# A change to a kernel

A Trainium2 kernel in Tile. Each change is traced through the code before it is run; then its result is given, and at the end why.

## The inputs

From the reference program:

~~~python
D_MODEL = 2048
BATCH = 1
SEQ = 256
DEPTH = 2
N_MIXERS = 2
N_SSM_LAYERS = (DEPTH + 1) // 2
N_ATTN_LAYERS = DEPTH // 2
SSM_EXPAND = 2
D_INNER = SSM_EXPAND * D_MODEL
SSM_HEAD_DIM = 64
SSM_HEADS = D_INNER // SSM_HEAD_DIM
SSM_GROUPS = 8
SSM_STATE = 128
CONV_WIDTH = 4
CHUNK = 128
CONV_DIM = D_INNER + 2 * SSM_GROUPS * SSM_STATE
IN_PROJ_DIM = D_INNER + CONV_DIM + SSM_HEADS
ATTN_GROUPS = ((128, 1), (512, 4), (2048, 16))
N_ATTN_GROUPS = len(ATTN_GROUPS)
HEADS_PER_GROUP = 16
ATTN_HEAD_DIM = 64
ATTN_WIDTH = HEADS_PER_GROUP * ATTN_HEAD_DIM
QKV_DIM = 3 * N_ATTN_GROUPS * ATTN_WIDTH
D_FF = 4 * D_MODEL
EPS = 1e-5
kernel_name = "hybrid_ssd_dilated_alibi_trunk"
_drawn_inputs = setup_inputs
def setup_inputs(seed: int = 0) -> dict:
    key = jax.random.key(seed)
    ks = jax.random.split(key, 20)
    f32 = jnp.float32
    nS, nA, L = N_SSM_LAYERS, N_ATTN_LAYERS, DEPTH
    def normal(k, shape, scale):
        return jax.random.normal(k, shape, f32) * scale
    x = jax.random.normal(ks[0], (BATCH, SEQ, D_MODEL), f32)
    norm_mix = 1.0 + normal(ks[1], (L, D_MODEL), 0.02)
    norm_mlp = 1.0 + normal(ks[2], (L, D_MODEL), 0.02)
    ssm_w_in = normal(ks[3], (nS, D_MODEL, IN_PROJ_DIM), D_MODEL ** -0.5)
    ssm_conv_w = normal(ks[4], (nS, CONV_WIDTH, CONV_DIM), CONV_WIDTH ** -0.5)
    ssm_conv_b = normal(ks[5], (nS, CONV_DIM), 0.02)
    dt0 = jnp.exp(jax.random.uniform(ks[6], (nS, SSM_HEADS), f32,
                                     math.log(1e-3), math.log(1e-1)))
    ssm_dt_bias = dt0 + jnp.log(-jnp.expm1(-dt0))
    ssm_a_log = jnp.log(jax.random.uniform(ks[7], (nS, SSM_HEADS), f32, 1.0, 16.0))
    ssm_d = 1.0 + normal(ks[8], (nS, SSM_HEADS), 0.02)
    ssm_norm_w = 1.0 + normal(ks[9], (nS, D_INNER), 0.02)
    ssm_w_out = normal(ks[10], (nS, D_INNER, D_MODEL), D_INNER ** -0.5)
    attn_w_qkv = normal(ks[11], (nA, D_MODEL, QKV_DIM), D_MODEL ** -0.5)
    attn_w_o = normal(ks[12], (nA, ATTN_WIDTH, D_MODEL), ATTN_WIDTH ** -0.5)
    mlp_w1 = normal(ks[13], (L, D_MODEL, D_FF), D_MODEL ** -0.5)
    mlp_w2 = normal(ks[14], (L, D_FF, D_MODEL), D_FF ** -0.5)
    final_norm = 1.0 + normal(ks[15], (D_MODEL,), 0.02)
    return {"x": x, "norm_mix": norm_mix, "norm_mlp": norm_mlp,
            "ssm_w_in": ssm_w_in, "ssm_conv_w": ssm_conv_w, "ssm_conv_b": ssm_conv_b,
            "ssm_dt_bias": ssm_dt_bias, "ssm_a_log": ssm_a_log, "ssm_d": ssm_d,
            "ssm_norm_w": ssm_norm_w, "ssm_w_out": ssm_w_out,
            "attn_w_qkv": attn_w_qkv, "attn_w_o": attn_w_o,
            "mlp_w1": mlp_w1, "mlp_w2": mlp_w2, "final_norm": final_norm}
def setup_inputs(seed=0):
    import zlib
    import numpy as np
    out = dict(_drawn_inputs(seed))
    spreads = {}
    factors = {'norm_mlp': 2.763, 'ssm_d': 5.63, 'ssm_norm_w': 3.545, 'final_norm': 2.749}
    for name, (base, spread) in spreads.items():
        noise = np.random.default_rng([zlib.crc32(name.encode()), seed]).standard_normal(out[name].shape)
        drawn = base * np.exp(spread * noise) if base else spread * noise
        out[name] = __import__('jax').numpy.asarray(drawn.astype(out[name].dtype))
    for name, factor in factors.items():
        out[name] = (out[name] * factor).astype(out[name].dtype)
    return out
~~~

## The kernel

This version passes the check below. Parts that the changes do not touch are left out, as marked.

~~~python
import math
from contextlib import ExitStack
import concourse.bass as bass
import concourse.tile as tile
from concourse import mybir
from concourse._compat import with_exitstack
F32 = mybir.dt.float32
F32R = mybir.dt.float32r
AF = mybir.ActivationFunctionType
ALU = mybir.AluOpType
AX = mybir.AxisListType
P = 128
S = 256
NH = S // P
D = 2048
KT = D // P
EPS = 1e-5
G = 8
HG = 8
HD = 64
NHEAD = G * HG
GW = HG * HD
CW = 4
NVEC = 2 * P + NHEAD + 34 + G * 6 * (CW + 1)
AG = 3
AH = 16
NHP = AH // 2
DILATION = (1, 4, 16)
WINDOW = (128, 512, 2048)
FAR = 3.0e38
DFF = 4 * D
FC = 8
LOOKAHEAD = 3
def alibi_slope(g, h):
    n = AG * AH
    return float(2.0 ** (-8.0 * (g * AH + h + 1) / n))
def unit_plan():
    plan = []
    pairs = {3: (0, 1), 5: (2, 3)}
    for g in range(G):
        plan += [("in", g, u) for u in range(6)]
        if g == 0:
            plan.append(("dt",))
        plan += [("in", g, u) for u in range(6, 10)]
        if g in pairs:
            plan += [("out", gg, j) for j in range(4) for gg in pairs[g]]
    for gs in ((4, 5), (6,), (7,)):
        plan += [("out", gg, j) for j in range(4) for gg in gs]
    plan += mlp_plan(0)
    for hp in range(NHP):
        plan += [("qk", hp, u) for u in range(6)] + [("v", hp, u) for u in range(4)]
    plan += [("o", kq, j) for kq in range(2) for j in range(4)]
    plan += mlp_plan(1)
    return plan
CHUNK_ORDER = ("U0 U1 P1 U2 P2 U3 U4 P5 D20 D21 P3 U5 U6 P6 U7 D30 P7 D31 P4").split()
WINOGRAD = {
    "P1": ("wa", 0, 0, True), "P2": ("raw", 1, 0, True), "P5": ("wa", 0, 1, False),
    "P3": ("wb", 1, 1, True), "P6": ("wa", 1, 1, False), "P7": ("wb", 0, 1, False),
    "P4": ("wa", 1, 0, False),
}
def mlp_plan(layer):
    plan = [("w1", layer, 0, u) for u in range(8)]
    for c in range(FC):
        if c + 1 < FC:
            for item in CHUNK_ORDER:
                if item[0] == "U":
                    plan.append(("w1", layer, c + 1, int(item[1])))
                elif item[0] == "P":
                    plan.append(("w2", layer, c, item))
                else:
                    plan.append(("w2", layer, c, int(item[1]), int(item[2])))
        else:
            plan += [("w2", layer, c, j, q) for j in range(4) for q in range(2)]
    return plan
@with_exitstack
def hybrid_trunk_kernel(ctx: ExitStack, tc: tile.TileContext, a: dict, out: bass.AP):
    nc = tc.nc
    const = ctx.enter_context(tc.tile_pool(name="const", bufs=1))
    wts = ctx.enter_context(tc.tile_pool(name="wts", bufs=1))
    work = ctx.enter_context(tc.tile_pool(name="work", bufs=1))
    psum = ctx.enter_context(tc.tile_pool(name="psum", bufs=1, space=bass.MemoryType.PSUM))
    dram = ctx.enter_context(tc.tile_pool(name="dram", bufs=1, space=bass.MemoryType.DRAM))
    def mm_bank(name):
        return psum.tile([P, 512], F32, tag="mm", name=name, bufs=4)
    def sm_bank(name):
        return psum.tile([P, 512], F32, tag="sm", name=name, bufs=4)
    x_res = const.tile([P, NH, D], F32, name="x_res")
    gains = const.tile([P, 4, KT], F32, name="gains")
    ident = const.tile([P, P], F32, name="ident")
    halves = const.tile([P, 32], F32, name="halfpow")
    halfpow = halves[:, :NH]
    nc.gpsimd.memset(halfpow, -0.5)
    nc.scalar.activation(halves[:, NH:2 * NH], halfpow, AF.Square)
    ssq_junk = const.tile([P, 512], F32, name="ssq_junk")
    nc.vector.memset(ssq_junk, 0.0)
    def warm(n):
        ps = sm_bank("warm")
        for _ in range(n):
            nc.tensor.matmul(ps, ssq_junk[:, :P], ssq_junk, start=True, stop=True)
    warm(2)
    plan = unit_plan()
    ready, load, high, low = {}, {}, {}, {}
    mlp_pool, sums_of = [None], {}
    cursor = [0, 0]
    latest = [None]
    def source(u):
        kind = u[0]
        if kind == "in":
            return a["w_in"][u[1] * 10 + u[2]], 2048
        if kind == "dt":
            return a["w_dt"], 2048
        if kind == "out":
            return a["w_out"][u[1] * 4 + u[2]], 2048
        if kind == "qk":
            return a["w_qk"][u[1] * 6 + u[2]], 2048
        if kind == "v":
            return a["w_v"][u[1] * 4 + u[2]], 1536
        if kind == "o":
            return a["w_o"][u[1] * 4 + u[2]], 2048
        if kind == "w1":
            return a["w1"][(u[1] * FC + u[2]) * 8 + u[3]], 2048
        if len(u) == 4:
            q, j = WINOGRAD[u[3]][1:3]
        else:
            j, q = u[3:]
        return a["w2"][((u[1] * FC + u[2]) * 4 + j) * 2 + q], 2048
    def fetch(i, ends=(16,)):
        src, n = source(plan[i])
        product = plan[i][3] if plan[i][0] == "w2" and len(plan[i]) == 4 else None
        where, _, _, begins = WINOGRAD.get(product, ("raw", 0, 0, True))
        if where == "raw":
            raw = wts.tile([P, 2048], F32, tag="raw", name=f"raw{i}", bufs=3)
        elif begins:
            raw = sums_of[where] = mlp_pool[0].tile([P, 2048], F32, tag=where, name=f"{where}{i}", bufs=1)
        else:
            raw = sums_of[where]
        wh = wts.tile([P, 2048], F32R, tag="wh", name=f"wh{i}", bufs=3)
        wl = wts.tile([P, 2048], F32R, tag="wl", name=f"wl{i}", bufs=3)
        ready[i] = (wh, wl)
        for k0, k1 in zip((0, *ends), ends):
            c = slice(k0 * n // 16, k1 * n // 16)
            if begins:
                load[i] = nc.sync.dma_start(raw[:, c], src[:, c]).ins
            else:
                nc.gpsimd.dma_start(raw[:, c], src[:, c], accum_op=ALU.add)
            with ExitStack() as order:
                if plan[i][0] in ("w1", "w2"):
                    order.enter_context(tc.issue_after(high[i - 1]))
                    order.enter_context(tc.issue_after(low[i - 1]))
                if product == "P4":
                    high[i] = nc.scalar.activation(wh[:, c], raw[:, c], AF.Copy, scale=-1.0).ins
                    low[i] = nc.vector.scalar_tensor_tensor(
                        wl[:, c], raw[:, c], -1.0, wh[:, c].bitcast(F32),
                        op0=ALU.mult, op1=ALU.subtract).ins
                else:
                    high[i] = nc.scalar.activation(wh[:, c], raw[:, c], AF.Copy).ins
                    low[i] = nc.vector.tensor_tensor(wl[:, c], raw[:, c], wh[:, c].bitcast(F32),
                                                     ALU.subtract).ins
            yield
    def take(*u):
        i = cursor[0]
        assert plan[i] == u, (plan[i], u)
        cursor[0] += 1
        while cursor[1] < min(len(plan), i + LOOKAHEAD):
            for _ in fetch(cursor[1], (8, 16) if cursor[1] < 6 else (16,)):
                pass
            cursor[1] += 1
        return ready.pop(i)
    def cols_units(us, xs, names, cuts=(), first=False, between=None):
        ws = [take(*u) for u in us]
        banks = [mm_bank(name) for name in names]
        ends = (0, *cuts, KT)
        for k0, k1 in zip(ends, ends[1:]):
            for (wh, wl), ps in zip(ws, banks):
                order = [(kt, part) for kt in range(k0, k1) for part in range(2)]
                if first and k0 == 0 and ps is banks[0]:
                    order[:4] = [(0, 1), (1, 1), (0, 0), (1, 0)]
                for kt, part in order:
                    n = S if part else 2 * S
                    latest[0] = nc.tensor.matmul(
                        ps[:, :n], (wh, wl)[part][:, kt * P:(kt + 1) * P],
                        xs[:, kt, :, :].rearrange("p a t -> p (a t)")[:, :n],
                        start=((kt, part) == order[0] and k0 == 0),
                        stop=((kt, part) == (KT - 1, 1)), skip_group_check=True).ins
                if between is not None and k0 == 0 and ps is banks[0]:
                    between()
        return banks
    def cols_many(us, xs, names, cuts=(12,)):
        banks = cols_units(us[:2], xs, names[:2], cuts, first=True)
        yield from banks
        for u, name in zip(us[2:], names[2:]):
            yield cols_units([u], xs, [name])[0]
    def cols_sum(ps, name):
        cross = work.tile([P, S], F32, tag="cross", name=name + "x", bufs=2)
        nc.scalar.activation(cross, ps[:, S:], AF.Copy)
        tot = work.tile([P, S], F32, tag="tot", name=name + "t", bufs=2)
        nc.vector.tensor_tensor(tot, ps[:, :S], cross, ALU.add)
        return tot
    def rows_unit(banks, us, lhs, k0, nk, n, first, last):
        ws = [take(*u) for u in us]
        kn = nk * len(us)
        for m in range(NH):
            t = slice(m * P, (m + 1) * P)
            for i in range(kn):
                wh, wl = ws[i // nk]
                c = slice((i % nk) * n, (i % nk + 1) * n)
                st, sp = first and i == 0, last and i == kn - 1
                hi, lo = lhs(k0 + i, 0, t), lhs(k0 + i, 1, t)
                nc.tensor.matmul(banks[m][:, :n], hi, wh[:, c], start=st, stop=False)
                nc.tensor.matmul(banks[m][:, :n], hi, wl[:, c], start=False, stop=False)
                latest[0] = nc.tensor.matmul(banks[m][:, :n], lo, wh[:, c], start=False, stop=sp).ins
    def add_residual(banks, j):
        for m in range(NH):
            xc = x_res[:, m, j * 512:(j + 1) * 512]
            nc.vector.tensor_tensor(xc, banks[m], xc, ALU.add)
    def root(dst, ssq, n, name):
        t = work.tile([P, NH], F32, tag="root", name=name, bufs=2)
        k = ssq.shape[-1]
        nc.vector.tensor_scalar(t[:, :k], ssq, 1.0 / n, EPS, ALU.mult, ALU.add)
        nc.gpsimd.tensor_tensor(dst, t[:, :k], halfpow[:, :k], ALU.pow)
    def split_x(xs, kt, src, gain):
        g = gain[:, kt:kt + 1]
        nc.scalar.activation(xs[:, kt, 0, :], src, AF.Copy, scale=g)
        nc.vector.scalar_tensor_tensor(xs[:, kt, 1, :], src, g, xs[:, kt, 0, :].bitcast(F32),
                                       op0=ALU.mult, op1=ALU.subtract)
    def squares(ssq, j):
        for m in range(NH):
            nc.scalar.activation(ssq_junk, x_res[:, m, j * 512:(j + 1) * 512], AF.Square,
                                 accum_out=ssq[:, m, j:j + 1])
    def along_rows(rs, name):
        ps = sm_bank(name + "b")
        for m in range(NH):
            nc.tensor.transpose(ps[:, m * P:(m + 1) * P], rs[:, m:m + 1].to_broadcast([P, P]), ident)
        rb = work.tile([P, S], F32, tag="rb", name=name + "rb", bufs=2)
        nc.scalar.activation(rb, ps[:, :S], AF.Copy)
        return rb
    class Normed:
        def __init__(self, i):
            self.i, self.name = i, f"xn{i}"
            self.xs = None
        def begin(self):
            self.ssq = work.tile([P, NH, 4], F32, tag="ssq", name=self.name + "q", bufs=2)
            self.xs = work.tile([P, KT, 2, S], F32R, tag="xs", name=self.name, bufs=1)
        def chunk(self, j):
            if self.xs is None:
                self.begin()
            for k2 in range(2):
                ps = sm_bank(f"{self.name}p{j}{k2}")
                for q in range(2):
                    kt = 4 * j + 2 * k2 + q
                    for m in range(NH):
                        nc.tensor.transpose(ps[:, q * S + m * P:q * S + (m + 1) * P],
                                            x_res[:, m, kt * P:(kt + 1) * P], ident)
                for q in range(2):
                    split_x(self.xs, 4 * j + 2 * k2 + q, ps[:, q * S:(q + 1) * S], gains[:, self.i])
            squares(self.ssq, j)
            if j == 3:
                self.factors()
        def factors(self, tot=None):
            name = self.name
            if tot is None:
                tot = work.tile([P, NH], F32, tag="ssqt", name=name + "s", bufs=2)
                nc.vector.tensor_reduce(tot, self.ssq, AX.X, ALU.add)
            self.rs = work.tile([P, NH], F32, tag="rs", name=name + "r", bufs=2)
            root(self.rs, tot, D, name + "rt")
            self.rb = along_rows(self.rs, name)
    def step_on(nx, j):
        if nx is not None:
            with tc.high_priority():
                nx.chunk(j)
    def ssm(nx):
        sp = ctx_ssm.enter_context(tc.tile_pool(name="ssm", bufs=1))
        n0 = Normed(0)
        n0.begin()
        xs = n0.xs
        loads = [fetch(0, (1, 4, 8, 12, 16)), fetch(1, (4, 8, 12, 16)), fetch(2, (4, 8, 12, 16))]
        cursor[1] = 3
        at = 0
        xt = []
        for j in range(4):
            n = KT if j == 0 else 0
            t = sp.tile([P, n + (8 if j else 4) * S], F32, tag="y3t", name=f"xt0_{j}", bufs=4)
# ... lines 283 to 297 left out
        vecs = sp.tile([P, -(-NVEC // 16) * 16], F32, name="vecs")[:, :NVEC]
# ... lines 299 to 304 left out
        sums = sp.tile([P, 4 * S], F32, tag="ab", name="xsq", bufs=1)
# ... lines 306 to 314 left out
        for i in range(2):
            t = sp.tile([P, S + 16], F32, name=f"upad{i}")[:, :S + 3]
            nc.gpsimd.memset(t[:, :3], 0.0)
            upad.append(t)
        sm = {}
        def steps():
            ps = cols_units([("dt",)], xs, ["dt"])[0]
            tot = cols_sum(ps, "dt")
            raw = sp.tile([P, P], F32, tag="dtraw", name="dtraw")
# ... lines 324 to 328 left out
            e = sp.tile([P, P], F32, name="dte")
            nc.vector.scalar_tensor_tensor(e, raw, -1.0, raw, op0=ALU.mult, op1=ALU.max)
            nc.scalar.activation(e, e, AF.Exp, scale=-1.0)
            den = sp.tile([P, P], F32, name="dtden")
# ... lines 333 to 336 left out
            s2 = sp.tile([P, P], F32, name="dts2")
# ... lines 338 to 352 left out
            dta = sp.tile([P, 2, NH, NHEAD], F32, name="dta")
# ... lines 354 to 358 left out
            acs = sp.tile([P, NH, NHEAD], F32, name="acs")
# ... lines 360 to 364 left out
            scratch = dram.tile([NH, NHEAD * P], F32, name="acs_rows")
# ... lines 366 to 368 left out
            dec = sp.tile([P, NHEAD], F32, name="dec")
# ... lines 370 to 372 left out
            eacs = sp.tile([P, NHEAD], F32, name="eacs")
# ... lines 374 to 376 left out
        def conv_tile(g, u, ps, tot=None):
# ... lines 378 to 383 left out
            acc = sp.tile([P, S], F32, tag="acc", name=name + "a", bufs=2)
# ... lines 385 to 388 left out
            o = sp.tile([P, S], F32, tag="conv", name=name + "o", bufs=7)
            nc.scalar.activation(o, acc, AF.Silu, bias=cw[:, 4:5])
            return o
        def split(src, n, tag, name):
            t = sp.tile([P, 2, n], F32R, tag=tag, name=name, bufs=2 if n == P else 1)
            nc.scalar.activation(t[:, 0], src, AF.Copy)
            nc.vector.tensor_tensor(t[:, 1], src, t[:, 0].bitcast(F32), ALU.subtract)
            return t
        def cross(ps, lhs, rhs):
            nc.tensor.matmul(ps, lhs[:, 0], rhs[:, 0], start=True, stop=False)
            nc.tensor.matmul(ps, lhs[:, 0], rhs[:, 1], start=False, stop=False)
            nc.tensor.matmul(ps, lhs[:, 1], rhs[:, 0], start=False, stop=True)
        def group(g, before):
# ... lines 402 to 436 left out
            for m in range(NH):
                z = sp.tile([P, GW], F32, tag="z", name=f"zs{g}_{m}", bufs=2)
                nc.scalar.activation(z, banks[m], AF.Silu, scale=n0.rs[:, m:m + 1])
                zs.append(z)
            ab = sp.tile([P, NH, HG, P], F32, tag="ab", name=f"ab{g}", bufs=1)
# ... lines 442 to 446 left out
            def bc(v):
                return v.unsqueeze(2).to_broadcast([P, HG, HD])
            def heads(t):
                return t.rearrange("p (h d) -> p h d", h=HG)
# ... lines 451 to 455 left out
            cb = sp.tile([P, NH, P], F32, tag="cb", name=f"cbm{g}", bufs=1)
# ... lines 457 to 471 left out
            for m in range(NH):
# ... lines 473 to 475 left out
                t = sp.tile([P, GW], F32, tag="xdt", name=f"xdt{g}_{m}", bufs=2)
                nc.vector.tensor_tensor(heads(t), heads(ps), bc(sm["dt"][:, m, hs]), ALU.mult)
                xdt.append(t)
                t = sp.tile([P, GW], F32, tag="xd", name=f"xd{g}_{m}", bufs=2)
                nc.vector.tensor_tensor(heads(t), heads(ps), bc(dskip[:, hs]), ALU.mult)
                xd.append(t)
                if m == 0:
                    t = sp.tile([P, GW], F32, tag="yo", name=f"xdd{g}", bufs=1)
# ... lines 484 to 494 left out
            for m in range(NH):
# ... lines 496 to 504 left out
                if m == 1:
                    ps = sm_bank(f"yo{g}")
                    cross(ps, cs, state)
                    yo = sp.tile([P, GW], F32, tag="yo", name=f"yos{g}", bufs=1)
# ... lines 509 to 511 left out
                sq = sp.tile([P, 1], F32, tag="sq", name=f"sq{g}_{m}", bufs=2)
                nc.scalar.activation(ssq_junk, y, AF.Square, accum_out=sq)
                rq = sp.tile([P, 1], F32, tag="rq", name=f"rq{g}_{m}", bufs=2)
# ... lines 515 to 518 left out
            y3t = sp.tile([P, 4, 2, S], F32R, tag="y3t", name=f"y3t{g}", bufs=4)
# ... lines 520 to 534 left out
            y3[g] = y3t
        def project(gs, nxt=None, before=None):
            for j in range(4):
                banks = [mm_bank(f"wo{gs[0]}_{j}_{m}") for m in range(NH)]
                for g in gs:
                    lhs = lambda k, part, t, g=g: y3[g][:, k, part, t]
                    rows_unit(banks, [("out", g, j)], lhs, 0, 4, 512, g == gs[0], g == gs[-1])
                add_residual(banks, j)
                step_on(nxt, j)
                if before is not None and j in (0, 3):
                    next(before, None)
        before = None
# ... lines 547 to 554 left out
        project((4, 5), before=before)
        project((6,))
        project((7,), nx)
    def attention(xn, nx):
        ap = ctx_att.enter_context(tc.tile_pool(name="att", bufs=1))
        dist = ap.tile([P, 3, AG, P], F32, name="dist")
        nc.scalar.dma_start(dist, a["dist"])
        xs, rs, rb = xn.xs, xn.rs, xn.rb
        lhs_x = lambda k, part, t: xs[:, k, part, t]
        oT = ap.tile([P, NHP, 2, S], F32R, name="oT")
        def probs(hp, hl, qb, qa, ka, kl):
            nm = f"{hp}_{hl}_{qb}"
            nk = (qb + 1) * P
            sc = ap.tile([P, AG, S], F32, tag="sc", name="sc" + nm, bufs=4)
# ... lines 569 to 578 left out
            mx = ap.tile([P, 1], F32, tag="mx", name="mx" + nm, bufs=2)
            nc.vector.tensor_reduce(mx, sc[:, :, :nk], AX.XY, ALU.max, negate=True)
            den = ap.tile([P, 1], F32, tag="den", name="den" + nm, bufs=2)
            nc.scalar.activation(sc[:, :, :nk], sc[:, :, :nk], AF.Exp, bias=mx, accum_out=den)
            rden = ap.tile([P, 1], F32, tag="rden", name="rden" + nm, bufs=2)
# ... lines 584 to 586 left out
        def pair(hp):
# ... lines 588 to 594 left out
            for u, ps in enumerate(made):
                tot = cols_sum(ps, names[u])
                t = ap.tile([P, S], F32, tag="qk", name=names[u] + "s", bufs=2)
# ... lines 598 to 600 left out
                for hl in range(2):
                    own = slice(hl * HD, (hl + 1) * HD)
                    far = slice((1 - hl) * HD, (2 - hl) * HD)
                    if u < AG:
                        both = ap.tile([P, S], F32R, tag="qa", name=f"qa{hp}_{g}_{hl}", bufs=9)
# ... lines 606 to 608 left out
                    else:
                        both = ap.tile([P, S], F32R, tag="ka", name=f"ka{hp}_{g}_{hl}", bufs=9)
                        nc.scalar.activation(both[own], t[own], AF.Copy)
                        nc.scalar.activation(both[far], both[own], AF.Copy)
                        low = ap.tile([P, S], F32R, tag="kl", name=f"kl{hp}_{g}_{hl}", bufs=9)
# ... lines 614 to 620 left out
            for m in range(NH):
                v = ap.tile([P, 384], F32, tag="v", name=f"vs{hp}_{m}", bufs=4)
# ... lines 623 to 625 left out
            for hl in range(2):
                sc = [probs(hp, hl, qb, qa, ka, kl) for qb in range(NH)]
                pT = ap.tile([P, AG, 3, P], F32, tag="pT", name=f"pT{hp}_{hl}", bufs=2)
# ... lines 629 to 640 left out
            for g in range(AG):
                for b in range(NH):
                    for hl in range(2):
                        hr = slice(hl * HD, (hl + 1) * HD)
                        nc.tensor.matmul(ps[hr, b * P:S], vs[b][:, g * P + hl * HD:g * P + (hl + 1) * HD],
                                         pTs[hl][:, g, 2 * b:2 + b, :].rearrange("p i k -> p (i k)"),
                                         start=(g == 0 and b == 0), stop=(g == AG - 1 and b == NH - 1),
                                         skip_group_check=True)
            nc.scalar.activation(oT[:, hp, 0, :], ps[:, :S], AF.Copy)
            nc.vector.tensor_tensor(oT[:, hp, 1, :], ps[:, :S], oT[:, hp, 0, :].bitcast(F32),
                                    ALU.subtract)
        for hp in range(NHP):
            pair(hp)
        lhs_o = lambda k, part, t: oT[:, k, part, t]
        for kq in range(2):
            for j in range(4):
                banks = [mm_bank(f"o{kq}_{j}_{m}") for m in range(NH)]
                rows_unit(banks, [("o", kq, j)], lhs_o, 4 * kq, 4, 512, True, True)
                add_residual(banks, j)
                if kq == 1:
                    step_on(nx, j)
    def mlp(layer, pool, xn, done):
        xs, rs, rb = xn.xs, xn.rs, xn.rb
        mlp_pool[0] = pool
        def in_order(make):
            with tc.issue_after(latest[0]):
                return make()
        def chunk(c):
            act = pool.tile([P, 8, 2, S], F32R, tag="act", name=f"act{layer}_{c}", bufs=2)
            r = pool.tile([P, 8, S], F32, tag="r", name=f"r{layer}_{c}", bufs=1)
            return act, r
        def evacuate(c, u, ps, act, r):
            name = f"h{layer}_{c}_{u}"
            tot = cols_sum(ps, name)
            t = r[:, u]
            nc.vector.scalar_tensor_tensor(t, tot, 0.0, rb, op0=ALU.max, op1=ALU.mult)
            nc.scalar.activation(t, t, AF.Square)
            nc.scalar.activation(act[:, u, 0, :], t, AF.Copy)
            nc.vector.tensor_tensor(act[:, u, 1, :], t, act[:, u, 0, :].bitcast(F32), ALU.subtract)
        def combine(c, r):
            t1, t2 = slice(0, P), slice(P, S)
            a11, a12, a21, a22 = r[:, :4, t1], r[:, 4:, t1], r[:, :4, t2], r[:, 4:, t2]
            s = [pool.tile([P, 4, P], F32, tag="s", name=f"s{layer}_{c}_{k}", bufs=2) for k in range(2)]
            parts = {}
            def split(k, t):
                parts[k] = pool.tile([P, 4, 2, P], F32R, tag=f"s{k}", name=f"sp{layer}_{c}_{k}", bufs=1)
                nc.scalar.activation(parts[k][:, :, 0], t, AF.Copy)
                nc.vector.tensor_tensor(parts[k][:, :, 1], t, parts[k][:, :, 0].bitcast(F32), ALU.subtract)
            nc.vector.tensor_tensor(s[0], a21, a22, ALU.subtract)
            split(1, s[0])
            nc.vector.scalar_tensor_tensor(s[1], s[0], -1.0, a11, op0=ALU.mult, op1=ALU.subtract)
            split(2, s[1])
            s4 = pool.tile([P, 4, P], F32, tag="s", name=f"s{layer}_{c}_3", bufs=2)
            nc.vector.scalar_tensor_tensor(s4, a12, -1.0, s[1], op0=ALU.mult, op1=ALU.subtract)
            split(4, s4)
            s3 = pool.tile([P, 4, P], F32, tag="s", name=f"s{layer}_{c}_2", bufs=2)
            nc.vector.tensor_tensor(s3, a11, a21, ALU.add)
            split(3, s3)
            return parts
        def product(c, item, ps, lhs, first):
            wh, wl = take("w2", layer, c, item)
            with tc.issue_after(latest[0]):
                for i in range(4):
                    n = slice(i * 512, (i + 1) * 512)
                    for part, w in ((0, wh), (0, wl), (1, wh)):
                        latest[0] = nc.tensor.matmul(
                            ps, lhs(i, part), w[:, n], start=(first and i == 0 and part == 0 and w is wh),
                            stop=(i == 3 and part == 1), skip_group_check=True).ins
        def put(m, j, ps, op):
            xc = x_res[:, m, j * 512:(j + 1) * 512]
            nc.vector.tensor_tensor(xc, xc, ps, op)
        act, r = chunk(0)
        us, names = [("w1", layer, 0, u) for u in range(8)], [f"h{layer}_0_{u}" for u in range(8)]
        for u, ps in enumerate(cols_many(us, xs, names)):
            evacuate(0, u, ps, act, r)
        for c in range(FC - 1):
            parts = combine(c, r)
            act_next, r_next = chunk(c + 1)
            banks = {}
            def half(k0, t):
                return lambda i, part: act[:, k0 + i, part, t]
            t1, t2 = slice(0, P), slice(P, S)
            of = {"P1": half(0, t1), "P2": half(4, t1), "P4": half(4, t2)}
            for k, item in ((1, "P5"), (2, "P6"), (3, "P7"), (4, "P3")):
                of[item] = lambda i, part, k=k: parts[k][:, i, part]
            lhs = lambda k, part, t: act[:, k, part, t]
            for item in CHUNK_ORDER:
                if item[0] == "U":
                    u = int(item[1])
                    ps = in_order(lambda: cols_units([("w1", layer, c + 1, u)], xs,
                                                     [f"h{layer}_{c + 1}_{u}"], first=(u == 0))[0])
                    evacuate(c + 1, u, ps, act_next, r_next)
                elif item[0] == "D":
                    j, q = int(item[1]), int(item[2])
                    if q == 0:
                        banks[j] = [mm_bank(f"d{layer}_{c}_{j}_{m}") for m in range(NH)]
                    in_order(lambda: rows_unit(banks[j], [("w2", layer, c, j, q)], lhs, 4 * q, 4, 512,
                                               q == 0, q == 1))
                    if q == 1:
                        add_residual(banks[j], j)
                else:
                    where = {"P1": "x", "P6": "x", "P7": "x", "P4": "x", "P5": "w", "P3": "w",
                             "P2": "z"}[item]
                    first = where not in banks
                    if first:
                        banks[where] = sm_bank(f"p{where}{layer}_{c}")
                    product(c, item, banks[where], of[item], first)
                    for m, j, op in {"P1": [(0, 0, ALU.add)], "P2": [(0, 0, ALU.add)],
                                     "P5": [(1, 1, ALU.add)], "P3": [(0, 1, ALU.subtract)],
                                     "P6": [(0, 1, ALU.subtract)], "P7": [(1, 1, ALU.add)],
                                     "P4": [(1, 0, ALU.subtract)]}[item]:
                        put(m, j, banks[where], op)
            act, r = act_next, r_next
        c = FC - 1
        lhs = lambda k, part, t: act[:, k, part, t]
        for j in range(4):
            banks = [mm_bank(f"d{layer}_{c}_{j}_{m}") for m in range(NH)]
            us = [("w2", layer, c, j, q) for q in range(2)]
            if j == 3:
                rows_unit(banks, us, lhs, 0, 4, 512, True, True)
            else:
                for q in range(2):
                    rows_unit(banks, us[q:q + 1], lhs, 4 * q, 4, 512, q == 0, q == 1)
            add_residual(banks, j)
            done(j)
    n1, n2, n3 = Normed(1), Normed(2), Normed(3)
    with ExitStack() as ctx_ssm:
        ssm(n1)
    with tc.tile_pool(name="mlp0", bufs=1) as pool:
        mlp(0, pool, n1, lambda j: step_on(n2, j))
    with ExitStack() as ctx_att:
        attention(n2, n3)
    with tc.tile_pool(name="mlp1", bufs=1) as pool:
        fin = []
        ssq = pool.tile([P, NH, 4], F32, name="fssq")
        mean = pool.tile([P, NH, 28], F32, name="fmean")[:, :, :2]
        xf = x_res
        def gained(j):
            if j == 0:
                fin.append(pool.tile([P, D], F32, tag="wb", name="fin", bufs=1))
                nc.scalar.dma_start(fin[0], a["final_norm"].to_broadcast([P, D]))
            c = slice(j * 512, (j + 1) * 512)
            for m in range(NH):
                nc.scalar.activation(ssq_junk, x_res[:, m, c], AF.Square, accum_out=ssq[:, m, j:j + 1])
                eng = nc.vector if j == 3 else nc.gpsimd
                eng.tensor_tensor(xf[:, m, c], x_res[:, m, c], fin[0][:, c], ALU.mult)
            if j == 2:
                nc.vector.tensor_reduce(mean[:, :, 0], ssq[:, :, :3], AX.X, ALU.add)
                nc.vector.tensor_scalar(mean[:, :, 0], mean[:, :, 0], 1.0 / D, EPS, ALU.mult, ALU.add)
        mlp(1, pool, n3, gained)
        assert cursor[0] == len(plan)
        for m in range(NH):
            ms = mean[:, m, 1:2]
            nc.vector.tensor_scalar(ms, ssq[:, m, 3:4], 1.0 / D, mean[:, m, 0:1], ALU.mult, ALU.add)
            rs = pool.tile([P, 1], F32, name=f"frs{m}")
            nc.gpsimd.tensor_tensor(rs, ms, halfpow[:, :1], ALU.pow)
# ... lines 797 to 803 left out
def _layout(inputs):
# ... lines 805 to 807 left out
    def cols(w):
        k, n = w.shape
        t = w.reshape(k // P, P, n // P, P).transpose(2, 1, 0, 3)
        return t.reshape(n // P, P, k)
    def rows(w, nk, n):
        k, m = w.shape
        t = w.reshape(k // (P * nk), nk, P, m // n, n).transpose(0, 3, 2, 1, 4)
        return t.reshape(k // (P * nk), m // n, P, nk * n)
# ... lines 816 to 827 left out
    order = []
# ... lines 829 to 835 left out
    w1 = np.stack([cols(f["mlp_w1"][l]) for l in range(2)])
    w2 = np.stack([rows(f["mlp_w2"][l], 4, 512).reshape(FC, 2, 4, P, 2048).transpose(0, 2, 1, 3, 4)
                   for l in range(2)])
# ... lines 839 to 851 left out
    return {
# ... lines 853 to 867 left out
        "w_o": cc(w_o.reshape(8, P, 2048)),
        "w1": cc(w1.reshape(-1, P, 2048)),
        "w2": cc(w2.reshape(-1, P, 2048)),
    }
def kernel(**inputs):
    import concourse.bacc as bacc
    from concourse.bass_utils import run_bass_kernel_spmd
    arrays = _layout(inputs)
    nc = bacc.Bacc("TRN2", target_bir_lowering=False, num_devices=1)
    aps = {k: nc.dram_tensor("in_" + k, v.shape, F32, kind="ExternalInput").ap() for k, v in arrays.items()}
    out = nc.dram_tensor("out_0", (S, D), F32, kind="ExternalOutput").ap()
    with tile.TileContext(nc, schedule_with_timeline_sim=True) as tc:
        hybrid_trunk_kernel(tc, aps, out)
    r = run_bass_kernel_spmd(nc, [{"in_" + k: v for k, v in arrays.items()}], core_ids=[0])
    return r.results[0]["out_0"].reshape(1, S, D)
~~~

## The check

Each version is built for the chip and then run in the instruction-level simulator with its race detector on. The run must end, and the outputs must be finite and agree with the reference within bounds. A version can fail by a data race, a semaphore race, a deadlock, NaN or inf, wrong values, a read of memory that it has not written, or a refusal by the build. The simulator fills memory that was never written with NaN and refuses most reads of bytes that still belong to an earlier tile. Tile gives a tile its slot at its first write; tiles of one tag take their slots in the order in which the code first writes them, while other ready work may be reordered; a deadlock over slots is found when the kernel is built. The race detector takes semaphore waits and drains, with what follows from them, as order. Queue order serves between TensorE's matmuls and transposes, except in the row-tile case below; on another engine it does not order a compute instruction's write after an earlier compute instruction's read, whatever the distance. It also counts as data races, when nothing orders them, two engines on one PSUM bank and 32-partition quadrant, reads included; two matmuls from different row tiles of one tiling mode into one bank and quadrant; and two Pool instructions in which different Q7 cores both read or both write the same 16 partitions, the cores being counted from each operand's start partition. A wait on an engine's compute instruction covers its earlier compute instructions. Most reads of SBUF or PSUM bytes last written under another tensor's name are refused, padding included.

## Change 1, to the kernel above

~~~diff
--- before.py
+++ after.py
@@ -30,7 +30,6 @@
 FAR = 3.0e38
 DFF = 4 * D
 FC = 8
-LOOKAHEAD = 3
 def alibi_slope(g, h):
     n = AG * AH
     return float(2.0 ** (-8.0 * (g * AH + h + 1) / n))
@@ -52,11 +51,10 @@
     plan += [("o", kq, j) for kq in range(2) for j in range(4)]
     plan += mlp_plan(1)
     return plan
-CHUNK_ORDER = ("U0 U1 P1 U2 P2 U3 U4 P5 D20 D21 P3 U5 U6 P6 U7 D30 P7 D31 P4").split()
-WINOGRAD = {
-    "P1": ("wa", 0, 0, True), "P2": ("raw", 1, 0, True), "P5": ("wa", 0, 1, False),
-    "P3": ("wb", 1, 1, True), "P6": ("wa", 1, 1, False), "P7": ("wb", 0, 1, False),
-    "P4": ("wa", 1, 0, False),
+CHUNK_ORDER = ("1a U0 1b U1 5a U2 5b 3a U3 3b U4 6a U5 6b 7a U6 7b 2a 4a U7 2b 4b").split()
+PRODUCTS = {
+    "1": ("A", 0, 0, "load"), "5": ("A", 0, 1, "add"), "6": ("A", 1, 1, "add"), "4": ("A", 1, 0, "sum"),
+    "3": ("B", 1, 1, "load"), "7": ("B", 0, 1, "add"), "2": ("raw", 1, 0, "load"),
 }
 def mlp_plan(layer):
     plan = [("w1", layer, 0, u) for u in range(8)]
@@ -65,10 +63,8 @@
             for item in CHUNK_ORDER:
                 if item[0] == "U":
                     plan.append(("w1", layer, c + 1, int(item[1])))
-                elif item[0] == "P":
+                else:
                     plan.append(("w2", layer, c, item))
-                else:
-                    plan.append(("w2", layer, c, int(item[1]), int(item[2])))
         else:
             plan += [("w2", layer, c, j, q) for j in range(4) for q in range(2)]
     return plan
@@ -80,10 +76,24 @@
     work = ctx.enter_context(tc.tile_pool(name="work", bufs=1))
     psum = ctx.enter_context(tc.tile_pool(name="psum", bufs=1, space=bass.MemoryType.PSUM))
     dram = ctx.enter_context(tc.tile_pool(name="dram", bufs=1, space=bass.MemoryType.DRAM))
+    class Slots:
+        def __init__(self, n):
+            self.order, self.user = list(range(n)), {}
+        def peek(self, among):
+            return next(k for k in self.order if k in among)
+        def use(self, k, i=None):
+            self.order.remove(k)
+            self.order.append(k)
+            self.user[k] = i
+            return k
+    banks_of, raws, splits = Slots(8), Slots(3), Slots(4)
+    def bank(name, among):
+        k = banks_of.use(banks_of.peek(among))
+        return psum.tile([P, 512], F32, tag=f"b{k}", name=name, bufs=1)
     def mm_bank(name):
-        return psum.tile([P, 512], F32, tag="mm", name=name, bufs=4)
+        return bank(name, range(4))
     def sm_bank(name):
-        return psum.tile([P, 512], F32, tag="sm", name=name, bufs=4)
+        return bank(name, range(4, 8))
     x_res = const.tile([P, NH, D], F32, name="x_res")
     gains = const.tile([P, 4, KT], F32, name="gains")
     ident = const.tile([P, P], F32, name="ident")
@@ -120,34 +130,49 @@
         if kind == "w1":
             return a["w1"][(u[1] * FC + u[2]) * 8 + u[3]], 2048
         if len(u) == 4:
-            q, j = WINOGRAD[u[3]][1:3]
+            q, j = PRODUCTS[u[3][0]][1:3]
+            j += 2 * (u[3][1] == "b")
         else:
             j, q = u[3:]
         return a["w2"][((u[1] * FC + u[2]) * 4 + j) * 2 + q], 2048
+    def chunked(i):
+        return plan[i][0] == "w1" and plan[i][2] > 0 or plan[i][0] == "w2" and len(plan[i]) == 4
+    def split_slot(i):
+        return splits.peek(range(4 if chunked(i) else 3))
     def fetch(i, ends=(16,)):
         src, n = source(plan[i])
-        product = plan[i][3] if plan[i][0] == "w2" and len(plan[i]) == 4 else None
-        where, _, _, begins = WINOGRAD.get(product, ("raw", 0, 0, True))
+        item = plan[i][3] if plan[i][0] == "w2" and len(plan[i]) == 4 else None
+        where, _, _, how = PRODUCTS[item[0]] if item else ("raw", 0, 0, "load")
         if where == "raw":
-            raw = wts.tile([P, 2048], F32, tag="raw", name=f"raw{i}", bufs=3)
-        elif begins:
-            raw = sums_of[where] = mlp_pool[0].tile([P, 2048], F32, tag=where, name=f"{where}{i}", bufs=1)
+            k = raws.use(raws.peek(range(2 if chunked(i) else 3)))
+            raw = wts.tile([P, 2048], F32, tag=f"raw{k}", name=f"raw{i}", bufs=1)
+        elif how == "load":
+            if where + item[1] == "Aa":
+                pool, tag = wts, f"raw{raws.use(2)}"
+            else:
+                pool, tag = mlp_pool[0], where + item[1]
+            raw = pool.tile([P, 2048], F32, tag=tag, name=f"{where}{item[1]}{i}", bufs=1)
         else:
-            raw = sums_of[where]
-        wh = wts.tile([P, 2048], F32R, tag="wh", name=f"wh{i}", bufs=3)
-        wl = wts.tile([P, 2048], F32R, tag="wl", name=f"wl{i}", bufs=3)
+            raw = sums_of[where + item[1]]
+        if item:
+            sums_of[where + item[1]] = raw
+        k = splits.use(split_slot(i), i)
+        pool = wts if k < 3 else mlp_pool[0]
+        wh = pool.tile([P, 2048], F32R, tag=f"wh{k}", name=f"wh{i}", bufs=1)
+        wl = pool.tile([P, 2048], F32R, tag=f"wl{k}", name=f"wl{i}", bufs=1)
         ready[i] = (wh, wl)
         for k0, k1 in zip((0, *ends), ends):
             c = slice(k0 * n // 16, k1 * n // 16)
-            if begins:
+            if how == "load":
                 load[i] = nc.sync.dma_start(raw[:, c], src[:, c]).ins
-            else:
+            elif how == "add":
                 nc.gpsimd.dma_start(raw[:, c], src[:, c], accum_op=ALU.add)
             with ExitStack() as order:
                 if plan[i][0] in ("w1", "w2"):
                     order.enter_context(tc.issue_after(high[i - 1]))
                     order.enter_context(tc.issue_after(low[i - 1]))
-                if product == "P4":
+                if how == "sum":
+                    nc.vector.tensor_tensor(raw[:, c], raw[:, c], sums_of["raw" + item[1]][:, c], ALU.add)
                     high[i] = nc.scalar.activation(wh[:, c], raw[:, c], AF.Copy, scale=-1.0).ins
                     low[i] = nc.vector.scalar_tensor_tensor(
                         wl[:, c], raw[:, c], -1.0, wh[:, c].bitcast(F32),
@@ -161,14 +186,14 @@
         i = cursor[0]
         assert plan[i] == u, (plan[i], u)
         cursor[0] += 1
-        while cursor[1] < min(len(plan), i + LOOKAHEAD):
+        while cursor[1] < len(plan) and splits.user.get(split_slot(cursor[1]), -1) < i:
             for _ in fetch(cursor[1], (8, 16) if cursor[1] < 6 else (16,)):
                 pass
             cursor[1] += 1
         return ready.pop(i)
-    def cols_units(us, xs, names, cuts=(), first=False, between=None):
+    def cols_units(us, xs, names, cuts=(), first=False, between=None, made=None):
         ws = [take(*u) for u in us]
-        banks = [mm_bank(name) for name in names]
+        banks = made or [mm_bank(name) for name in names]
         ends = (0, *cuts, KT)
         for k0, k1 in zip(ends, ends[1:]):
             for (wh, wl), ps in zip(ws, banks):
@@ -662,41 +687,57 @@
     def mlp(layer, pool, xn, done):
         xs, rs, rb = xn.xs, xn.rs, xn.rb
         mlp_pool[0] = pool
+        left, right = slice(0, P), slice(P, S)
         def in_order(make):
             with tc.issue_after(latest[0]):
                 return make()
-        def chunk(c):
-            act = pool.tile([P, 8, 2, S], F32R, tag="act", name=f"act{layer}_{c}", bufs=2)
-            r = pool.tile([P, 8, S], F32, tag="r", name=f"r{layer}_{c}", bufs=1)
-            return act, r
-        def evacuate(c, u, ps, act, r):
-            name = f"h{layer}_{c}_{u}"
-            tot = cols_sum(ps, name)
-            t = r[:, u]
-            nc.vector.scalar_tensor_tensor(t, tot, 0.0, rb, op0=ALU.max, op1=ALU.mult)
-            nc.scalar.activation(t, t, AF.Square)
-            nc.scalar.activation(act[:, u, 0, :], t, AF.Copy)
-            nc.vector.tensor_tensor(act[:, u, 1, :], t, act[:, u, 0, :].bitcast(F32), ALU.subtract)
-        def combine(c, r):
-            t1, t2 = slice(0, P), slice(P, S)
-            a11, a12, a21, a22 = r[:, :4, t1], r[:, 4:, t1], r[:, :4, t2], r[:, 4:, t2]
-            s = [pool.tile([P, 4, P], F32, tag="s", name=f"s{layer}_{c}_{k}", bufs=2) for k in range(2)]
-            parts = {}
-            def split(k, t):
-                parts[k] = pool.tile([P, 4, 2, P], F32R, tag=f"s{k}", name=f"sp{layer}_{c}_{k}", bufs=1)
-                nc.scalar.activation(parts[k][:, :, 0], t, AF.Copy)
-                nc.vector.tensor_tensor(parts[k][:, :, 1], t, parts[k][:, :, 0].bitcast(F32), ALU.subtract)
-            nc.vector.tensor_tensor(s[0], a21, a22, ALU.subtract)
-            split(1, s[0])
-            nc.vector.scalar_tensor_tensor(s[1], s[0], -1.0, a11, op0=ALU.mult, op1=ALU.subtract)
-            split(2, s[1])
-            s4 = pool.tile([P, 4, P], F32, tag="s", name=f"s{layer}_{c}_3", bufs=2)
-            nc.vector.scalar_tensor_tensor(s4, a12, -1.0, s[1], op0=ALU.mult, op1=ALU.subtract)
-            split(4, s4)
-            s3 = pool.tile([P, 4, P], F32, tag="s", name=f"s{layer}_{c}_2", bufs=2)
-            nc.vector.tensor_tensor(s3, a11, a21, ALU.add)
-            split(3, s3)
-            return parts
+        class Chunk:
+            def __init__(self, c):
+                name = f"{layer}_{c}"
+                self.c = c
+                self.a1 = [pool.tile([P, 4, 2, P], F32R, tag="a1", name="a1" + name, bufs=2)]
+                self.a2 = pool.tile([P, 4, 2, S], F32R, tag="a2", name="a2" + name, bufs=2)
+                self.r = pool.tile([P, 8, S], F32, tag="r", name="r" + name, bufs=1)
+            def evacuate(self, u, ps):
+                tot = cols_sum(ps, f"h{layer}_{self.c}_{u}")
+                t = self.r[:, u]
+                nc.vector.scalar_tensor_tensor(t, tot, 0.0, rb, op0=ALU.max, op1=ALU.mult)
+                nc.scalar.activation(t, t, AF.Square)
+                a, t = (self.a1[0][:, u], t[:, left]) if u < 4 else (self.a2[:, u - 4], t)
+                nc.scalar.activation(a[:, 0], t, AF.Copy)
+                nc.vector.tensor_tensor(a[:, 1], t, a[:, 0].bitcast(F32), ALU.subtract)
+            def complete(self):
+                a = pool.tile([P, 4, 2, P], F32R, tag="Bb", name=f"a1r{layer}_{self.c}", bufs=1)
+                t = self.r[:, :4, right]
+                nc.scalar.activation(a[:, :, 0], t, AF.Copy)
+                nc.vector.tensor_tensor(a[:, :, 1], t, a[:, :, 0].bitcast(F32), ALU.subtract)
+                self.a1.append(a)
+            def plain(self, k, part, t):
+                if k < 4:
+                    return self.a1[t.start // P][:, k, part]
+                return self.a2[:, k - 4, part, t]
+            def combine(self):
+                r, c = self.r, self.c
+                a11, a12, a21, a22 = r[:, :4, left], r[:, 4:, left], r[:, :4, right], r[:, 4:, right]
+                even = ssq_junk.rearrange("p (k t) -> p k t", k=4)
+                odd = pool.tile([P, 4, P], F32, tag="s", name=f"s{layer}_{c}", bufs=1)
+                of = {"1": lambda i, part: self.a1[0][:, i, part],
+                      "2": lambda i, part: self.a2[:, i, part, left],
+                      "4": lambda i, part: self.a2[:, i, part, right]}
+                def split(item, t):
+                    sp = pool.tile([P, 4, 2, P], F32R, tag="s" + item, name=f"sp{layer}_{c}_{item}", bufs=1)
+                    nc.scalar.activation(sp[:, :, 0], t, AF.Copy)
+                    nc.vector.tensor_tensor(sp[:, :, 1], t, sp[:, :, 0].bitcast(F32), ALU.subtract)
+                    of[item] = lambda i, part: sp[:, i, part]
+                nc.vector.tensor_tensor(even, a21, a22, ALU.subtract)
+                split("5", even)
+                nc.vector.scalar_tensor_tensor(odd, even, -1.0, a11, op0=ALU.mult, op1=ALU.subtract)
+                split("6", odd)
+                nc.vector.scalar_tensor_tensor(even, a12, -1.0, odd, op0=ALU.mult, op1=ALU.subtract)
+                split("3", even)
+                nc.vector.tensor_tensor(odd, a11, a21, ALU.add)
+                split("7", odd)
+                return of
         def product(c, item, ps, lhs, first):
             wh, wl = take("w2", layer, c, item)
             with tc.issue_after(latest[0]):
@@ -706,53 +747,39 @@
                         latest[0] = nc.tensor.matmul(
                             ps, lhs(i, part), w[:, n], start=(first and i == 0 and part == 0 and w is wh),
                             stop=(i == 3 and part == 1), skip_group_check=True).ins
-        def put(m, j, ps, op):
-            xc = x_res[:, m, j * 512:(j + 1) * 512]
-            nc.vector.tensor_tensor(xc, xc, ps, op)
-        act, r = chunk(0)
+        cur = Chunk(0)
         us, names = [("w1", layer, 0, u) for u in range(8)], [f"h{layer}_0_{u}" for u in range(8)]
         for u, ps in enumerate(cols_many(us, xs, names)):
-            evacuate(0, u, ps, act, r)
+            cur.evacuate(u, ps)
+        banks = {}
+        put = {"1": ("x", 0, 0, ALU.add), "6": ("x", 0, 1, ALU.subtract), "7": ("x", 1, 1, ALU.add),
+               "4": ("x", 1, 0, ALU.subtract), "5": ("w", 1, 1, ALU.add), "3": ("w", 0, 1, ALU.subtract),
+               "2": ("z", 0, 0, ALU.add)}
+        place = {"wa": 2, "wb": 3, "xa": 4, "xb": 5, "za": 6, "zb": 7}
         for c in range(FC - 1):
-            parts = combine(c, r)
-            act_next, r_next = chunk(c + 1)
-            banks = {}
-            def half(k0, t):
-                return lambda i, part: act[:, k0 + i, part, t]
-            t1, t2 = slice(0, P), slice(P, S)
-            of = {"P1": half(0, t1), "P2": half(4, t1), "P4": half(4, t2)}
-            for k, item in ((1, "P5"), (2, "P6"), (3, "P7"), (4, "P3")):
-                of[item] = lambda i, part, k=k: parts[k][:, i, part]
-            lhs = lambda k, part, t: act[:, k, part, t]
+            of = cur.combine()
+            nxt = Chunk(c + 1)
             for item in CHUNK_ORDER:
                 if item[0] == "U":
-                    u = int(item[1])
-                    ps = in_order(lambda: cols_units([("w1", layer, c + 1, u)], xs,
-                                                     [f"h{layer}_{c + 1}_{u}"], first=(u == 0))[0])
-                    evacuate(c + 1, u, ps, act_next, r_next)
-                elif item[0] == "D":
-                    j, q = int(item[1]), int(item[2])
-                    if q == 0:
-                        banks[j] = [mm_bank(f"d{layer}_{c}_{j}_{m}") for m in range(NH)]
-                    in_order(lambda: rows_unit(banks[j], [("w2", layer, c, j, q)], lhs, 4 * q, 4, 512,
-                                               q == 0, q == 1))
-                    if q == 1:
-                        add_residual(banks[j], j)
-                else:
-                    where = {"P1": "x", "P6": "x", "P7": "x", "P4": "x", "P5": "w", "P3": "w",
-                             "P2": "z"}[item]
-                    first = where not in banks
-                    if first:
-                        banks[where] = sm_bank(f"p{where}{layer}_{c}")
-                    product(c, item, banks[where], of[item], first)
-                    for m, j, op in {"P1": [(0, 0, ALU.add)], "P2": [(0, 0, ALU.add)],
-                                     "P5": [(1, 1, ALU.add)], "P3": [(0, 1, ALU.subtract)],
-                                     "P6": [(0, 1, ALU.subtract)], "P7": [(1, 1, ALU.add)],
-                                     "P4": [(1, 0, ALU.subtract)]}[item]:
-                        put(m, j, banks[where], op)
-            act, r = act_next, r_next
+                    u, name = int(item[1]), f"h{layer}_{c + 1}_{item[1]}"
+                    ps = in_order(lambda: cols_units([("w1", layer, c + 1, u)], xs, [name],
+                                                     made=[bank(name, range(2))])[0])
+                    nxt.evacuate(u, ps)
+                    continue
+                key, m, j, op = put[item[0]]
+                key += item[1]
+                first = item[0] in "15" or item[0] == "2" and c == 0
+                if first:
+                    banks[key] = bank(f"p{key}{layer}_{c}", [place[key]])
+                product(c, item, banks[key], of[item[0]], first)
+                if item[0] != "2" or c == FC - 2:
+                    j += 2 * (item[1] == "b")
+                    xc = x_res[:, m, j * 512:(j + 1) * 512]
+                    nc.vector.tensor_tensor(xc, xc, banks[key], op)
+            cur = nxt
         c = FC - 1
-        lhs = lambda k, part, t: act[:, k, part, t]
+        cur.complete()
+        lhs = cur.plain
         for j in range(4):
             banks = [mm_bank(f"d{layer}_{c}_{j}_{m}") for m in range(NH)]
             us = [("w2", layer, c, j, q) for q in range(2)]
@@ -777,7 +804,7 @@
         xf = x_res
         def gained(j):
             if j == 0:
-                fin.append(pool.tile([P, D], F32, tag="wb", name="fin", bufs=1))
+                fin.append(pool.tile([P, D], F32, tag="Ba", name="fin", bufs=1))
                 nc.scalar.dma_start(fin[0], a["final_norm"].to_broadcast([P, D]))
             c = slice(j * 512, (j + 1) * 512)
             for m in range(NH):
@@ -873,7 +900,7 @@
     import concourse.bacc as bacc
     from concourse.bass_utils import run_bass_kernel_spmd
     arrays = _layout(inputs)
-    nc = bacc.Bacc("TRN2", target_bir_lowering=False, num_devices=1)
+    nc = bacc.Bacc("TRN2", target_bir_lowering=False, num_devices=1, dynamic_dma_scratch_size=4096)
     aps = {k: nc.dram_tensor("in_" + k, v.shape, F32, kind="ExternalInput").ap() for k, v in arrays.items()}
     out = nc.dram_tensor("out_0", (S, D), F32, kind="ExternalOutput").ap()
     with tile.TileContext(nc, schedule_with_timeline_sim=True) as tc:
~~~

### Trace

1. Hunks in order.
- `LOOKAHEAD` goes. `WINOGRAD` becomes `PRODUCTS`. `CHUNK_ORDER` now has 14 products (seven per column half a/b) and no plain `D` units.
- `Slots` gives explicit LRU slots. PSUM tags become `b0`..`b7`, bufs=1.
- `fetch` uses tags `raw0-2`, `wh0-3`, `wl0-3`, `Ab`, `Ba`, `Bb`, a tensor add for product 4, and no DMA there.
- `take` prefetches by slot user. `cols_units` gains `made`.
- `mlp` gains `Chunk` with `a1`, `a2`, `r`, `s`, `s5`, `s6`, `s3`, `s7`. `ssq_junk` becomes scratch. Bank z is kept across chunks.
- `fin` moves to tag `Ba`. The DMA scratch becomes 4096.

2. Algebra: is it valid on columns 2 and 3, which were plain before? Take Bqj as stored. A runs B00, B00+B01, S=B00+B01+B11, then -(S+B10). B runs B11, B11+B01. The sums are s5=a21-a22, s6=-s5-a11, s3=-a12-s6, s7=a11+a21.
- C01 = -(P1+P6)-(P5+P3). The a11 terms give -(B00-S+B11)=B01, a12 gives B11, and a21, a22 cancel.
- C11 = P1+P6+P7+P5: a11 gives 0, a21 gives B01, a22 gives B11.
- C10 = -(P1+P6+P7+P4) = a21B00+a22B10. C00 = P1+P2.

The identities hold on unmodified blocks, so the passing code needs no host change to w2 for columns 0 and 1. Part of `_layout` is left out, but the last chunk uses these blocks plainly. `j += 2 * (u[3][1] == "b")` selects blocks 2 and 3 consistently in `source` and in the write to `x_res`.

3. Order within a bank. x sees 1, 6, 7, 4; w sees 5, 3. Each `tensor_tensor(xc, xc, banks[key], op)` follows its product: add (0,0), subtract (0,1), add (1,1), subtract (1,0), with w giving add (1,1) and subtract (0,1). These are the prefixes step 2 needs.

4. Bank z. `first = item[0] in "15" or item[0] == "2" and c == 0`: at c=0 2a opens b6 with start. At c=3 it accumulates. At c=6 it accumulates, and `c == FC - 2` adds it to (0,0) and (0,2). Could another start clear b6 or b7 meanwhile? U units use `range(2)`, w uses 2 and 3, x uses 4 and 5; `cols_sum` takes no bank, and `done` runs only after the loop. By the Trainium skill's PSUM page a start clears bits only in its own 2 KiB bank, so the z sum survives.

5. Product 4's weights. Who writes `sums_of["rawa"]`? Fetch of 2a loads it and `if item: sums_of[where + item[1]] = raw` records it; 4a is next in the plan. Its add reads A (through 6a) and B10, as the former accumulating DMA did. With 2a in raw0, U7 takes raw1 and 2b raw0 again; that tile's release depends on 4a's add, which comes earlier. Both operands are SBUF fp32 on VectorE, 128 partitions from partition 0: legal.

6. Is raw2 overwritten while `Aa` lives? From 1a to 4a every other fetch is chunked: `range(2 if chunked(i) else 3)` keeps to raw0 and raw1. Prefetch of the last chunk's plain units comes after 4b in fetch order, so raw2 there waits for 4a's reads.

7. Prefetch by hand. Start: units 0-2 in slots 0-2. At i=0 unit 3's slot has user 0, and 0<0 is false. At i=1 unit 3 goes in; then user 1 stops it. That is index i+2, the old limit. In MLP 0, take of u5 fetches u7, then 1a sees slot 3 as LRU with user -1 and fetches it; U0 sees user u5 and stops. `mlp_pool[0]` is already set. Mid-chunk the limit is i+3. At the end, plain units skip slot 3. A unit due for taking always finds users below i, so `ready.pop(i)` has its key. In layer 1, slot 3's user is old and the tag lies in the new pool.

8. Paired takes: u1's take writes wh of unit 3 before unit 0's matmuls in text. The release collects all accessors of unit 0's tile, and neither those matmuls nor their inputs depend on unit 3, so no cycle forms.

9. PSUM round robin: a bank held while four others are requested in its range, and read after them, would deadlock. In printed lines, `cols_many` holds two and then evacuates each; `project`, attention's output and the MLP tail hold two; `chunk` uses each bank at once. Parts of `group`, `steps`, `pair` and `probs` are left out, so their lifetimes remain a residual risk.

10. Activations. u<4 writes `a1[0][:, u]` [P,2,128]; u>=4 writes `a2[:, u-4]` [P,2,256]. Products 1, 2 and 4 read a11, a12, a22 there. The last chunk needs a21: `complete` writes it in `Bb` before `plain` reads it through `t.start // P`. `Bb`'s last user is 7b of c=6. `r` is read by `combine` before the next chunk's evacuation.

11. `even` and `odd`: even, split 5, odd, split 6, even again, split 3, odd again. The second `even` reads `odd`, so its wait on that write covers that instruction's own read of `even`; it must also follow split 5's subtract on VectorE. The second `odd` must follow reads by split 6 and the second `even`; both are accesses to one tracked tile, and Tile generates the semaphores for such WAR pairs. The ScalarE reads become waits likewise. `squares` writes `ssq_junk` under the same tile.

12. Space, bytes per partition in mlp1.
- const: 16384+256+512+128+2048=19328.
- wts: 9×8192=73728.
- work: 4096+2048+32768+256=39168.
- pool: Ab, Ba, Bb 24576; wh3, wl3 16384; a1 8192; a2 16384; r 8192; s 2048; four splits 16384; fssq, fmean and frs 320; total 92480.

Sum 224704. The limit is about 225,100, leaving about 400. PSUM has eight 2 KiB tags. Lines 797 to 803 are left out; a large tile there would break this, but `xf = x_res` keeps the result in place. Each accumulating DMA is [128, 2048] with 8 KiB rows, few descriptors; the Trainium skill does not give a capacity for a 4096-byte scratch.

13. Order on queues: `issue_after(high[i-1])` and `low[i-1]` follow plan order, and the new add sits in the same block, after `low[i-1]` on VectorE. PE follows `latest[0]`. Slot waits point to earlier units, so no cycle.

14. Weighing. No fault is met in the printed code. The riskiest new access is z held in b6 and b7 over seven chunks, closed by `place` and `made=[bank(name, range(2))]`. What remains is the margin of about 400 bytes and bank lifetimes in unseen lines. The forecast is a pass.

Verdict before the run: it passes the check (chance of passing: 76 in 100).

### Result

The version passed the check.

## Why change 1 passed

A near version deadlocked:

~~~text
DeadlockException: Deadlock detected!
Tile raw275_10853 (needed by I-10856, InstDMACopy from kernel.py::167) is waiting for a slot of tag 'raw2' of pool 'wts' (bufs=1); all of that tag's slots are held by Aa253_10187.
Tile raw268_10667 (needed by I-10670, InstDMACopy from kernel.py::167) is waiting for a slot of tag 'raw1' of pool 'wts' (bufs=1); all of that tag's slots are held by raw263_10516.
Tile Bb262_10497 (needed by I-10500, InstDMACopy from kernel.py::167) is waiting for a slot of tag 'Bb' of pool 'mlp0' (bufs=1); all of that tag's slots are held by a1r0_7_10288.
[cut]
~~~

From that version to this one:

~~~diff
--- before.py
+++ after.py
@@ -697,6 +697,4 @@
                 self.c = c
                 self.a1 = [pool.tile([P, 4, 2, P], F32R, tag="a1", name="a1" + name, bufs=2)]
-                if c == FC - 1:
-                    self.a1.append(pool.tile([P, 4, 2, P], F32R, tag="Bb", name="a1r" + name, bufs=1))
                 self.a2 = pool.tile([P, 4, 2, S], F32R, tag="a2", name="a2" + name, bufs=2)
                 self.r = pool.tile([P, 8, S], F32, tag="r", name="r" + name, bufs=1)
@@ -706,11 +704,13 @@
                 nc.vector.scalar_tensor_tensor(t, tot, 0.0, rb, op0=ALU.max, op1=ALU.mult)
                 nc.scalar.activation(t, t, AF.Square)
-                if u < 4:
-                    parts = [(a[:, u], t[:, m * P:(m + 1) * P]) for m, a in enumerate(self.a1)]
-                else:
-                    parts = [(self.a2[:, u - 4], t)]
-                for a, src in parts:
-                    nc.scalar.activation(a[:, 0], src, AF.Copy)
-                    nc.vector.tensor_tensor(a[:, 1], src, a[:, 0].bitcast(F32), ALU.subtract)
+                a, t = (self.a1[0][:, u], t[:, left]) if u < 4 else (self.a2[:, u - 4], t)
+                nc.scalar.activation(a[:, 0], t, AF.Copy)
+                nc.vector.tensor_tensor(a[:, 1], t, a[:, 0].bitcast(F32), ALU.subtract)
+            def complete(self):
+                a = pool.tile([P, 4, 2, P], F32R, tag="Bb", name=f"a1r{layer}_{self.c}", bufs=1)
+                t = self.r[:, :4, right]
+                nc.scalar.activation(a[:, :, 0], t, AF.Copy)
+                nc.vector.tensor_tensor(a[:, :, 1], t, a[:, :, 0].bitcast(F32), ALU.subtract)
+                self.a1.append(a)
             def plain(self, k, part, t):
                 if k < 4:
@@ -779,4 +779,5 @@
             cur = nxt
         c = FC - 1
+        cur.complete()
         lhs = cur.plain
         for j in range(4):
~~~

The near version broke at tag `Bb`, one slot shared by the load for product 3b (and 7b's addition) and by the right-half split of the last chunk's first activations. The rule, from the stated Tile behaviour and the message: a slot goes to tiles of a tag in the order of their first writes and frees only after the last access.

In the near version `Chunk(7)` put the tile in `self.a1`, and `evacuate` first wrote it at U0 of c=6. The load of 3b comes later in code: 1a is 253, so 3b is 253+9=262, and `Bb262_10497` waits on `a1r0_7_10288`. That tile frees only after the plain products. Their first unit, 275, waits for `raw2`, held by `Aa253_10187`, whose last user 4a (271) has its conversions behind 262's through `order.enter_context(tc.issue_after(high[i - 1]))` and the `low` line. The cycle closes. `raw263_10516` (U4) is likely stuck behind 262 the same way; the message is cut.

Here `cur.complete()` stands after the loop, so `a1r` is first written after 3b and 7b of c=6 and waits only for them. Its source `self.r[:, :4, right]` is still live, since no later `Chunk` takes `r`. Chip behaviour: not run.

The trace in hindsight. The forecast was right. Step 10 decided it: "`Bb`'s last user is 7b of c=6", with `complete` writing afterwards. It did not ask what an earlier first write would do, and step 14 ranked bank z as the riskiest access instead. Step 13's cycle argument speaks of units and does not cover the `a1r` tile. Step 9's "would deadlock" is too strong: by step 8's own argument a slot wait closes a cycle only if the release depends on the waiting work, and a later read that needs none of the four banks may be reordered before them. Recounted: the 22-item chunk, the i+3 prefetch, the block identities and the 224704-byte sum with about 400 spare all hold. The pass settles the doubts over the small margin, the 4096-byte scratch and the bank lifetimes for the build and simulator only. Step 9 rested partly on left-out lines, as did the remainder in steps 2 and 12.

To carry over. When a tile is moved onto a one-slot tag that streamed loads also use, check that its first write comes after the last of those loads in code order, or that its release does not depend on work queued behind a later one of them.
